# A change to a kernel

A Trainium2 kernel in raw Bass. Each change is traced through the code before it is run; then its result is given, and at the end why.

## The inputs

From the reference program:

~~~python
D_MODEL = 1024
BATCH = 1
SEQ = 512
DEPTH = 2
D_MIX = D_MODEL
N_DIRS = 2
DN_HEADS = 4
DN_DK = 128
DN_DV = 128
DN_KEY = DN_HEADS * DN_DK
DN_VAL = DN_HEADS * DN_DV
DN_CONV = 5
DN_CHUNK = 64
HY_WIDTH = D_MIX - DN_VAL
HY_ORDER = 2
HY_SHORT = 3
HY_EMB = 33
HY_FILTER_HIDDEN = 64
HY_DIRS = 2
HY_FAST_DECAY_PCT = 0.3
HY_SLOW_DECAY_PCT = 1.5
HY_DECAY_TARGET = 1e-2
D_FF = 2816
RMS_EPS = 1e-6
_O_Q = DN_KEY
_O_K = 2 * DN_KEY
_O_V = _O_K + DN_VAL
_O_Z = _O_V + DN_VAL
_O_B = _O_Z + N_DIRS * DN_HEADS
_O_A = _O_B + N_DIRS * DN_HEADS
D_IN = _O_A + 3 * HY_WIDTH
IN_SPLITS = (_O_Q, _O_K, _O_V, _O_Z, _O_B, _O_A)
N_MIXERS = 2
N_ATTN_LAYERS = (DEPTH + 1) // 2
N_POOL_LAYERS = DEPTH // 2
GRID_W = 64
EPS = 1e-6
HEAD_DIM = 64
N_HEADS = D_MODEL // HEAD_DIM
N_KV_HEADS = 4
GQA_GROUP = N_HEADS // N_KV_HEADS
Q_BLOCK = 128
ROPE_THETA = 10000.0
ROPE_PAIRS = HEAD_DIM // 4
QKV_DIM = (N_HEADS + 2 * N_KV_HEADS) * HEAD_DIM
POOL_WINDOWS = (2, 4, 8, 16)
MEM_LEN = 256
def setup_inputs(seed=0):
    out = dict(first_inputs(seed))
    for name, value in second_inputs(seed + 1).items():
        if name != "x":
            out[name + "_2"] = value
    return out
def setup_inputs(seed=0):
    import zlib
    import numpy as np
    out = dict(_drawn_inputs(seed))
    spreads = {}
    factors = {'ffn1_norm': 2.858,
     'dn_norm': 4.247,
     'hy_f_freq': 7.313,
     'hy_norm': 2.939,
     'ffn2_norm': 4.752,
     'attn_norm_2': 5.619,
     'attn_q_gain_2': 8.0,
     'attn_k_gain_2': 8.0,
     'xattn_norm_2': 7.494,
     'mem_norm_2': 5.213,
     'ffn_conv_b_2': 8.218,
     'pool_norm_2': 2.741,
     'pool_scale_2': 2.694,
     'ffn_norm_2': 3.156}
    for name, (base, spread) in spreads.items():
        noise = np.random.default_rng([zlib.crc32(name.encode()), seed]).standard_normal(out[name].shape)
        drawn = base * np.exp(spread * noise) if base else spread * noise
        out[name] = __import__('jax').numpy.asarray(drawn.astype(out[name].dtype))
    for name, factor in factors.items():
        out[name] = (out[name] * factor).astype(out[name].dtype)
    return out
~~~

## The kernel

This version passes the check below. Parts that the changes do not touch are left out, as marked.

~~~python
import math
from contextlib import ExitStack, contextmanager
import numpy as np
import concourse.bass as bass
from concourse import mybir
F32 = mybir.dt.float32
F32R = mybir.dt.float32r
ACT = mybir.ActivationFunctionType
ALU = mybir.AluOpType
AXIS = mybir.AxisListType
P = 128
T = 512
D = 1024
DEPTH = 2
KD = D // P
TT = T // P
# ... lines 17 to 21 left out
HY = 512
HYT = HY // P
ORDERS = 2
HY_CONV = 3
EMB = 33
HID = 64
# ... lines 28 to 32 left out
POOL_WINDOWS = (2, 4, 8, 16)
# ... lines 34 to 59 left out
    def sem(self, what):
        if what not in self.made:
            self.made[what] = self.sems.enter_context(self.nc.semaphore(f"{self.name}_{what}"))
        return self.made[what]
# ... lines 64 to 88 left out
    def sem(self, what):
        return self.stage.sem(self.prefix + what)
class Steps:
    def __init__(self, eng, sem):
        self.eng, self.sem, self.count, self.base = eng, sem, 0, 0
    def then_wait(self, ins):
        ins.then_inc(self.sem, 1)
        self.count += 1
        self.eng.wait_ge(self.sem, self.base + self.count)
    @contextmanager
    def loop(self, i, turns, per_turn):
        before, self.base, self.count = self.base + self.count, self.base + self.count + i * per_turn, 0
# ... lines 101 to 116 left out
class Early:
    def __init__(self, nc, ctx, m, name, src, first, slots=(0, 1), kind=None, ahead=AHEAD):
        self.nc, self.m, self.src, self.first, self.slots, self.kind = nc, m, src, first, slots, kind
# ... lines 120 to 123 left out
    def load(self, sp, S, turns=None):
# ... lines 125 to 132 left out
    def split_act(self, act, S, used=None, slot=0):
# ... lines 134 to 138 left out
    def split_dve(self, dve, S, slot=0):
# ... lines 140 to 143 left out
    def second_act(self, act, S, used=None):
        if self.kind in ("pairs", "rows"):
            self.split_act(act, S, used, 1)
    def second_dve(self, dve, S):
        if self.kind in ("pairs", "rows"):
            self.split_dve(dve, S, 1)
    def products(self, pe, S, mean=None):
# ... lines 151 to 164 left out
        elif self.kind == "rows":
# ... lines 166 to 181 left out
    def out_products(self, pe, S, slot, j, tiles=range(KD // 2, KD), start=True):
# ... lines 183 to 188 left out
class Ring:
# ... lines 190 to 195 left out
    def loads(self, sp, S, src, first, turns, base, width=UNIT):
# ... lines 197 to 201 left out
    def begin_act(self, act, nc, S):
        act.sem_inc(S.sem("w_hi0"), 1)
        if self.early.kind is not None:
            act.sem_inc(S.sem("w_hi1"), 1)
# ... lines 206 to 208 left out
    def begin_dve(self, dve, nc, S):
        dve.sem_inc(S.sem("w_split0"), 1)
        if self.early.kind is not None:
            dve.sem_inc(S.sem("w_split1"), 1)
        else:
            self.split_dve(dve, nc, S, 1, 0)
    def split_act(self, act, nc, S, slot, turn, width=UNIT):
# ... lines 216 to 218 left out
    def split_dve(self, dve, nc, S, slot, turn, width=UNIT):
# ... lines 220 to 225 left out
def square_dve(nc, m, steps, d, done=None):
    steps.then_wait(nc.vector.tensor_tensor(m.sq[:, :], m.x[:, d, :], m.x[:, d, :], ALU.mult))
    last = nc.vector.tensor_tensor(m.ssq[:, :], m.ssq[:, :], m.sq[:, :], ALU.add)
# ... lines 229 to 240 left out
def refine_rsqrt(nc, steps, y, root, square, tmp, eps=EPS):
    steps.then_wait(nc.vector.reciprocal(y, root))
    steps.then_wait(nc.vector.tensor_tensor(tmp, y, y, ALU.mult))
    steps.then_wait(nc.vector.scalar_tensor_tensor(tmp, square, eps, tmp, op0=ALU.add, op1=ALU.mult))
# ... lines 245 to 253 left out
def residual_dve(dve, nc, m, S, steps, d, psum, scale, gain, free=None):
# ... lines 255 to 257 left out
    if free is not None:
        dve.sem_inc(free, 1)
# ... lines 260 to 265 left out
def pair_pe(pe, nc, m, S, ring, i, base, x_tiles, first=None, free="pair_free", after=None, bank=0, slots=(0, 1)):
# ... lines 267 to 280 left out
def free_banks(dve, S, free="pair_free"):
    for slot in range(2):
        dve.sem_inc(S.sem(f"{free}{slot}"), 1)
# ... lines 284 to 339 left out
def gated_ffn(nc, m, early, name, w_pair, pair_first, w_down, down_first, scale, own_gain, gain, then, inner=None):
# ... lines 341 to 348 left out
    with Stage(nc, name) as S:
# ... lines 350 to 533 left out
        def _(dve):
# ... lines 535 to 537 left out
            for b in range(2):
                dve.sem_inc(S.sem(f"down_free{b}"), 1)
# ... lines 540 to 544 left out
            def gated_plain(slot, i):
# ... lines 546 to 550 left out
                dve.sem_inc(S.sem(f"banks_free{slot}"), 1)
# ... lines 552 to 669 left out
def conv_ffn(nc, m, early, name, w_pair, pair_first, w_down, down_first, scale, gain, then, conv_column):
# ... lines 671 to 673 left out
    with Stage(nc, name) as S:
# ... lines 675 to 749 left out
        def _(dve):
# ... lines 751 to 754 left out
            for b in range(2):
                dve.sem_inc(S.sem(f"down_free{b}"), 1)
            inverse_dve(dve, nc, m, S, steps)
            def turn(i, next_width):
                for slot in range(2):
# ... lines 760 to 769 left out
                    dve.sem_inc(S.sem(f"banks_free{slot}"), 1)
# ... lines 771 to 822 left out
        last = nc.tensor.matmul(m.bank[7][:, at + t:at + t + 1], ssq[:, t * P:(t + 1) * P], m.inv_d[:, 0:1],
                                start=True, stop=True)
# ... lines 825 to 830 left out
def rows_pe(pe, nc, m, S, ring, turn, banks, x_tile, tiles, waits=None, ahead=0):
    for slot in range(2):
        pe.wait_ge(S.sem(f"w_split{slot}"), turn + 1)
        for t, k4 in [(t, k4) for k4 in range(4) for t in range(tiles)] if slot == 0 else \
# ... lines 835 to 846 left out
            if k4 == 3:
                last.then_inc(S.sem(f"rows{slot}"), 1)
def attention(nc, m, io, early, gain, out_early, then):
# ... lines 850 to 864 left out
    with ExitStack() as ctx:
        o_region(nc, ctx, m, "a")
        with Stage(nc, "attn") as S:
# ... lines 868 to 883 left out
            ident = S.sb("ident", [P, P], F32R)
# ... lines 885 to 921 left out
            def _(pe):
                def rows(c, t, slot, first=0):
# ... lines 924 to 929 left out
                    last.then_inc(S.sem(f"rows{slot}"), 1)
# ... lines 931 to 933 left out
                for t in range(TT):
                    rows(0, t, 0, AHEAD_ROWS)
                weights_of(0, 1)
                for t in range(TT):
                    rows(0, t, 1)
                pe.wait_ge(S.sem("inverted"), 1)
                weights_of(1, 0)
                for t in range(TT):
                    rows(1, t, 0)
                weights_of(1, 1)
                for t in range(TT):
                    rows(1, t, 1)
                    if t == 1:
                        pe.wait_ge(S.sem("row_lo"), TT)
                        pe.wait_ge(S.sem("v_out"), TT)
                        for kv in range(A_KV):
                            for tt in range(TT):
                                src = k_rot[:, tt, kv, 0:2, :].rearrange("p two d -> p (two d)")
                                last = nc.tensor.matmul(m.bank[kv][:, tt * P:(tt + 1) * P], src, ident[:, :],
                                                        start=True, stop=True)
                            last.then_inc(S.sem("k_turned"), 1)
                for kv in range(A_KV):
                    pe.wait_ge(S.sem("k_moved"), kv + 1)
                    for tt in range(TT):
                        src = k_rot[:, tt, kv, 2:4, :].rearrange("p two d -> p (two d)")
                        last = nc.tensor.matmul(m.bank[kv][:, tt * P:(tt + 1) * P], src, ident[:, :],
# ... lines 960 to 962 left out
                for t in range(2):
                    pe.wait_ge(S.sem("k_moved"), A_KV + t + 1)
                    rows(2, t, 0)
                weights_of(2, 1)
                for t in range(2):
                    rows(2, t, 1)
                pe.wait_ge(S.sem("raw_out"), 1)
                rows(2, 2, 0)
                rows(2, 2, 1)
                def turn(h):
# ... lines 973 to 976 left out
                    for t in range(TT):
                        src = rot[:, h % 2, h // 2, t, :, :].rearrange("p two d -> p (two d)")
                        last = nc.tensor.matmul(m.bank[2][:, t * P:(t + 1) * P], src, ident[:, :], start=True, stop=True)
                    last.then_inc(S.sem("turned"), 1)
# ... lines 981 to 989 left out
                def turn_c(h):
# ... lines 991 to 993 left out
                    nc.tensor.transpose(m.bank[3][0:TT, 0:P], c_col[:, TT * h:TT * h + TT], m.ident[:, :])\
# ... lines 995 to 1017 left out
                for i in range(LAST):
                    if i + 1 < A_HEADS:
                        turn(i + 1)
                    for half in range(2):
# ... lines 1022 to 1028 left out
                        if i == 0:
                            if half == 0:
                                pe.wait_ge(S.sem("raw_out"), 2)
                            rows(2, 3, half)
# ... lines 1033 to 1037 left out
            def _(act):
# ... lines 1039 to 1078 left out
                nc.scalar.activation(ident[:, :], m.ident[:, :], ACT.Copy)
# ... lines 1080 to 1116 left out
                for i in range(LAST):
                    for half in range(2):
# ... lines 1119 to 1125 left out
                        if half == 0:
# ... lines 1127 to 1143 left out
                            if i in (A_HEADS, A_HEADS + 1):
                                slot = i - A_HEADS
                                out_early.split_act(act, S, (S.sem(f"rows{slot}"), 3 * TT), slot)
# ... lines 1147 to 1172 left out
            def _(dve):
# ... lines 1174 to 1256 left out
                def move_queries(h):
                    dve.wait_ge(S.sem("turned"), h + 1)
# ... lines 1259 to 1311 left out
def cross_attention(nc, m, io, i, early, gain, out_early, then):
# ... lines 1313 to 1315 left out
    with ExitStack() as ctx:
# ... lines 1317 to 1324 left out
        with Stage(nc, f"xproj{i}") as S:
# ... lines 1326 to 1352 left out
            def turned_bank(st):
                return m.bank[6 + st]
# ... lines 1355 to 1357 left out
            def _(pe):
# ... lines 1359 to 1399 left out
                def turn_weights(h):
# ... lines 1401 to 1405 left out
                    for st in range(MT):
                        for t in range(TT):
                            last = nc.tensor.transpose(turned_bank(st)[:, t * P:(t + 1) * P],
                                                       prob[:, h % 2, t, st * P:(st + 1) * P], m.ident[:, :])
                        last.then_inc(S.sem("turned"), 1)
# ... lines 1411 to 1451 left out
            def _(act):
# ... lines 1453 to 1457 left out
                def exponentials(h, halves=(0, 1)):
                    for half in halves:
                        act.wait_ge(S.sem("max_done"), 2 * h + half + 1)
                        if h >= 2:
                            act.wait_ge(S.sem("turned"), 2 * (h - 1))
# ... lines 1463 to 1466 left out
                def turned_out(h):
                    for st in range(MT):
                        act.wait_ge(S.sem("turned"), 2 * h + st + 1)
                        if h >= 2:
                            act.wait_ge(S.sem("o_done"), 2 * (h - 1))
                        nc.scalar.activation(prob_t[:, h % 2, st, :], turned_bank(st)[:, :], ACT.Copy)\
# ... lines 1473 to 1497 left out
                for c in range(2):
                    for slot in range(2):
                        act.wait_ge(S.sem(f"rows{slot}"), MT * (c + 1))
# ... lines 1501 to 1525 left out
            def _(dve):
# ... lines 1527 to 1546 left out
                nc.vector.tensor_tensor(m.diag[:, :, :], for_heads(m.ident[:, :], TT), over_heads(m.mem_rinv[:, 0:TT], P),
# ... lines 1548 to 1577 left out
                def turned_rests(h):
                    for st in range(MT):
                        dve.wait_ge(S.sem("turned_out"), 2 * h + st + 1)
                        nc.vector.tensor_tensor(prob_t_lo[:, h, st, :], turned_bank(st)[:, :],
# ... lines 1582 to 1643 left out
def pool_mixer(nc, m, io, i, early, gain, then):
    scale_column = column2(m, i, C2_SCALE)
    with Stage(nc, "pool") as S:
# ... lines 1647 to 1649 left out
        rows = S.sb("rows", [P, len(POOL_WINDOWS), TT, 2 * P])
# ... lines 1651 to 1657 left out
        def _(pe):
# ... lines 1659 to 1661 left out
            def windowed(g):
                pe.wait_ge(S.sem("scaled"), TT * (g + 1))
                pe.wait_ge(S.sem(f"band{g}"), 16)
                for j in range(2):
# ... lines 1666 to 1668 left out
                    for a, b, blocks in pool_segments():
                        for t in blocks:
                            at = a - (t * P - REACH)
                            last = nc.tensor.matmul(m.bank[4 + d % 3][:, a:b], rows[:, g, t, j * P:(j + 1) * P],
# ... lines 1673 to 1680 left out
            pe.sem_inc(S.sem("mapped"), 2)
# ... lines 1682 to 1689 left out
        def _(act):
            token_root_act(act, nc, m, S)
            act.wait_ge(S.sem("inverted"), 1)
            def scaled(g):
                act.wait_ge(S.sem("mapped"), g + 1)
                for t in range(TT):
                    nc.scalar.activation(rows[:, g, t, :], m.bank[2 * (g % 2) + t // 2][:, t % 2 * 2 * P:(t % 2 + 1) * 2 * P],
# ... lines 1697 to 1731 left out
def mixer_in(nc, m, early, io, L, qkv_t, z_t, hy_t, fold, hid, gates, taps):
    first = L * 14
    col = lambda at: m.cols[:, L * N_COLS + at:L * N_COLS + at + 1]
    with Stage(nc, f"mixin{L}") as S:
# ... lines 1736 to 1741 left out
        ba_t = place("ba_t", [16, T])
        sqs = place("sqs", [P, 4, T])
        feats, w1, w23, vec = place("feats", [EMB, T]), place("w1", [EMB, P]), place("w23", [HID, 2 * P]), place("vec", [P, 4])
# ... lines 1745 to 1747 left out
        half = T // 2
        folded = nc.alloc_sbuf_tensor_at(f"mixin{L}_folded", [P, 2, HYT, half], F32, offset=m.o_at)
        def bank_of(n):
            return m.bank[n % 4]
        @S.block.sync
        def _(sp):
            sp.dma_start(ba[:, :], io["w_ba"][L]).then_inc(S.sem("ba_loaded"), 16)
            for dst, src in ((feats[:, :], io["c_feats"]), (w1[:, :], io["hy_f_w1"][L]), (w23[:, :], io["hy_f_w23"][L]),
                             (vec[:, :], io["hy_f_vec"][L])):
# ... lines 1757 to 1770 stand in the diff
            values.pe = pe
            def pair(turn, first=None):
                def after(slot):
                    tile = 2 * (2 * turn + slot - 2)
                    if 0 <= tile < 2 * HEADS:
                        values.pe_squares(sqs, range(tile, tile + 2))
                pair_pe(pe, nc, m, S, ring, turn, 0, h_tile, first=first, after=after)
            def network(n):
                if n:
                    pe.wait_ge(S.sem("hidden"), n)
                    nc.tensor.matmul(m.bank[6][:, :], w23[:, (n - 1) * P:n * P], layer[0:HID, :], start=True, stop=True)\
# ... lines 1782 to 1795 left out
            for t in range(TT):
                last = nc.tensor.transpose(m.bank[5][:, t * 16:(t + 1) * 16], ba_t[:, t * P:(t + 1) * P],
                                           m.ident[0:16, 0:16])
            last.then_inc(S.sem("ba_turned"), 1)
# ... lines 1800 to 1804 left out
            network(1)
            pair(5)
            network(2)
            pair(6)
            pe.wait_ge(S.sem("sums_out"), 1)
            pe.wait_ge(S.sem("reduced"), 3)
            for n in range(4):
                pe.wait_ge(S.sem("folded_value"), n // 2 + 1)
                for c in range(HYT):
# ... lines 1814 to 1819 stand in the diff
            ring.begin_act(act, nc, S)
            root_act(act, nc, m, S)
            act.wait_ge(S.sem("ba_loaded"), 16)
            nc.scalar.activation(ba_hi[:, :], ba[:, :], ACT.Copy).then_inc(S.sem("ba_hi"), 1)
            def finish(n):
                if n < 12:
                    act.wait_ge(S.sem("convolved"), n + 1)
                    nc.scalar.activation(qkv_t[:, n, :], mid[:, n % 4, :], ACT.Silu).then_inc(S.sem("qkv_out"), 1)
                    if n < 2 * HEADS:
# ... lines 1829 to 1835 left out
            def sine(n):
# ... lines 1837 to 1839 left out
                else:
                    half = T // 2
                    nc.scalar.activation(hid[0:HID, :], arg[0:HID, :], ACT.Sin)
                    nc.scalar.activation(hid[HID:P, 1:half], arg[HID:P, half:T - 1], ACT.Sin)
                    nc.scalar.activation(hid[HID:P, half:T], arg[HID:P, 0:half], ACT.Sin)
# ... lines 1845 to 1876 left out
        def _(dve):
            steps = Steps(dve, S.sem("dve_steps"))
            values.dve = dve
            ring.begin_dve(dve, nc, S)
            free_banks(dve, S)
            inverse_dve(dve, nc, m, S, steps)
            dve.wait_ge(S.sem("ba_hi"), 1)
            nc.vector.tensor_tensor(ba_lo[:, :], ba[:, :], ba_hi[:, :].bitcast(F32), ALU.subtract)\
                .then_inc(S.sem("ba_split"), 1)
            def tap(dst, src, shift, weight):
# ... lines 1887 to 1893 stand in the diff
                    for i, (shift, w) in enumerate(((-2, 0), (-1, 1), (1, 3), (2, 4))):
                        last = tap(mid[:, n % 4, :], src, shift, col(C_DNCONV + DN_CONV * n + w))
                        if i < 3:
                            steps.then_wait(last)
                    last.then_inc(S.sem("convolved"), 1)
                elif n >= 16:
                    h = n - 16
                    dve.wait_ge(S.sem("mid_tap"), n - 3)
                    for shift, w in ((-1, 0), (1, 2)):
                        steps.then_wait(tap(hy_t[:, h, :], src, shift, col(C_HYCONV + HY_CONV * h + w)))
# ... lines 1904 to 1909 left out
                steps.then_wait(nc.vector.tensor_scalar(arg[:, :], m.bank[6][:, :], vec[:, n:n + 1], vec[:, 3:4],
                                                        ALU.add, ALU.mult))
                steps.then_wait(nc.vector.tensor_scalar(turns_[:, :], arg[:, :], 1 / (2 * math.pi), MAGIC, ALU.mult, ALU.add))
                steps.then_wait(nc.vector.tensor_scalar(turns_[:, :], turns_[:, :], -MAGIC, None, ALU.add))
                for part in (-TURN_HI, -TURN_LO):
                    steps.then_wait(nc.vector.scalar_tensor_tensor(arg[:, :], turns_[:, :], part, arg[:, :],
                                                                   op0=ALU.mult, op1=ALU.add))
                nc.vector.tensor_scalar(arg[:, :], arg[:, :], PI_BELOW, -PI_BELOW, ALU.min, ALU.max)\
                    .then_inc(S.sem("reduced"), 1)
# ... lines 1919 to 1924 stand in the diff
                    dve.wait_ge(S.sem("convolved"), min(n - 1, 12))
                nc.vector.tensor_tensor(dst, bank_of(n)[:, :], m.rb[:, :], ALU.mult).then_inc(S.sem("raw"), 1)
                if j:
                    dve.wait_ge(S.sem("raw"), n + 1)
                    dve.sem_inc(S.sem(f"pair_free{slot}"), 1)
                if n == 5:
                    dve.wait_ge(S.sem("ba_done"), 1)
                    nc.vector.tensor_tensor(ba_t[:, :], m.bank[4][0:16, :], m.rb[0:16, :], ALU.mult)\
                        .then_inc(S.sem("ba_out"), 1)
                if n in SINES:
# ... lines 1935 to 1942 stand in the diff
                        nc.vector.tensor_tensor(folded[:, i, :, :], hy_t[:, 0:HYT, 0:half],
                                                hy_t[:, 0:HYT, half:T][:, :, ::-1], op).then_inc(S.sem("folded_value"), 1)
                if n == 13:
                    values.dve_first(steps)
                if n == 14:
                    values.dve_lengths(steps)
                if n == 15:
# ... lines 1950 to 1956 stand in the diff
    N = 2 * HEADS * TT
    a, neg = gates.tmp[:, 0], gates.tmp[:, 1]
    def dve_first(steps):
        dtb = m.cols[:, L * N_COLS + C_DTB:L * N_COLS + C_DTB + 8].unsqueeze(1).broadcast_to([P, TT, 8])
        v.dve.wait_ge(S.sem("raw_gates"), 1)
        steps.then_wait(nc.vector.tensor_tensor(a, gates.raw[:, :, 8:16], dtb, ALU.add))
        steps.then_wait(nc.vector.tensor_scalar(neg, a, -1.0, None, ALU.mult))
        nc.vector.tensor_tensor(gates.tmp[:, 2], a, neg, ALU.min).then_inc(S.sem("minus_abs"), 1)
        v.dve.wait_ge(S.sem("minus_abs"), 1)
# ... lines 1966 to 1972 left out
        for to, beta in ((gates.beta_r, gates.beta), (gates.beta_r2, gates.beta_r)):
# ... lines 1974 to 1990 left out
    def act_raw(bank):
        v.act.wait_ge(S.sem("ba_turned"), 1)
# ... lines 1993 to 2042 left out
def delta_places(nc, m, L):
# ... lines 2044 to 2047 left out
    at = m.hy_at + TT * HY * 4
# ... lines 2049 to 2055 left out
def first_turn(nc, m, gates, made, qkv_t):
# ... lines 2057 to 2084 left out
        for l, b in enumerate(lanes):
            act.wait_ge(S.sem("gap_signs"), l + 1)
            nc.scalar.activation(b.across[:, :, :], b.across[:, :, :], ACT.Exp)
            nc.scalar.activation(b.down[:, :, :], b.down[:, :, :], ACT.Exp, scale=-1.0)
    def pe_keys(pe, S):
        for l, b in enumerate(lanes):
            pe.wait_ge(S.sem("gaps"), l + 1)
            for h in range(HEADS):
                k = qkv_t[:, HEADS + h, b.chunk * P:(b.chunk + 1) * P]
# ... lines 2094 to 2099 stand in the diff
        def placed(name, shape):
            at = (nc.sbuf_base + 31) // 32 * 32
            return S.sb(name, shape), at
        table = S.sb("dft", [P, DFT_COLS])
        spec, spec_at = placed("spec", [P, ORDERS, 2, TT, HY])
        w, fade = taps_from
        w_at, fade_at = m.w_raw_at, m.w_raw_at + UNIT * 4
        assert nc.sbuf_base <= m.w_raw_at
        def view(at, n, width):
# ... lines 2109 to 2114 left out
        size = 2 * TT * HY * 4
        both = over("both", [P, ORDERS, 2, TT, HY], m.o_at)
        prod = [over(f"prod{o}", [P, 2, TT, HY], m.o_at, o * size) for o in range(ORDERS)]
        rows = over("rows", [P, ORDERS, TT, HY], m.hy_at, HYT * T * 4)
        z = fold[:, :, :, :].rearrange("p a t c -> p (a t) c")
        skip = over("skip", [1, ORDERS * HY], spec_at)
        gates_back = over("gates_back", [P, 2 * HYT, half], spec_at, size + 2 * HYT * half * 4)
        tmp = over("tmp", [P, 4, HY], fade_at)
        odd_part = over("odd_part", [P, 2, HY], w_at)
# ... lines 2124 to 2130 stand in the diff
            for i in range(3):
                sp.dma_start(table[:, 2048 * i:2048 * (i + 1)], io["c_dft"][:, 2048 * i:2048 * (i + 1)])\
                    .then_inc(S.sem(f"dft{i}"), 16)
        @S.block.gpsimd
        def _(pool):
            nc.gpsimd.tensor_copy(gates_back[:, :, :], hy_t[:, HYT:3 * HYT, half:T][:, :, ::-1])\
# ... lines 2137 to 2156 stand in the diff
                        last = nc.tensor.matmul(bank[:, :], m.ident[0:1, :], skip[:, o * HY:(o + 1) * HY],
                                                start=False, stop=True)
                last.then_inc(S.sem("taps"), 1)
# ... lines 2160 to 2166 stand in the diff
                                                (lag_cos, lag_sin)[part][:, t, f * P:(f + 1) * P],
                                                both[:, o, part, t, :], start=(t % 2 == 0), stop=(t % 2 == 1))
                    last.then_inc(S.sem(("even_lags", "odd_lags")[odd]), 1)
            def forward(o, f):
                n = o * TT + f
                if n >= 2:
                    pe.wait_ge(S.sem("multiplied"), n - 1)
                for part, table_ in enumerate((plus, minus)):
                    for t in range(2):
                        last = nc.tensor.matmul(m.bank[4 + 2 * (n % 2) + part][:, :], table_[:, t, f * P:(f + 1) * P],
                                                fold[:, (part + ODD[f]) % 2, t, :], start=(t == 0), stop=(t == 1))
                last.then_inc(S.sem("forward"), 1)
            def backward(o, *tiles):
# ... lines 2180 to 2185 stand in the diff
                                pe.wait_ge(S.sem("multiplied"), o * TT + f + 1)
                            i = (part + ODD[f]) % 2
                            last = nc.tensor.matmul(m.bank[2 * t + part][:, :],
# ... lines 2189 to 2205 stand in the diff
                if k == 2:
                    pe.wait_ge(S.sem("combined"), 2 * TT)
                spectrum(0, k)
            pe.wait_ge(S.sem("dft1"), 16)
            forward(0, 0)
            forward(0, 1)
            spectrum(1, 0)
            forward(0, 2)
            spectrum(1, 1)
# ... lines 2215 to 2221 stand in the diff
            for f in range(TT):
                if f == 1:
                    pe.wait_ge(S.sem("spectrum_out"), 8)
                forward(1, f)
            backward(1, 0)
            turn0.pe_spread(pe, S)
            backward(1, 1)
# ... lines 2229 to 2237 stand in the diff
                if n >= 2:
                    act.wait_ge(S.sem("spectrum_out"), n - 1)
                nc.scalar.activation(odd_lags[:, n % 2, :], lag_bank(n, 1)[:, :], ACT.Copy)\
                    .then_inc(S.sem("odd_out"), 1)
            odd_moved(0)
            odd_moved(1)
            for n in range(2, 7):
                odd_moved(n)
            for o in range(ORDERS):
                if o:
                    odd_moved(7)
                for t in range(2):
                    act.wait_ge(S.sem("convolved1"), 2 * o + t + 1)
                    if o:
                        act.wait_ge(S.sem("unfolded"), t + 1)
                    nc.scalar.activation(odd_part[:, t, :], m.bank[2 * t + 1][:, :], ACT.Copy)\
                        .then_inc(S.sem("odd_part"), 1)
            turn0.act_grown(act, S)
# ... lines 2256 to 2269 stand in the diff
                even, odd = lag_bank(n, 0)[:, :], odd_lags[:, n % 2, :]
                dve.wait_ge(S.sem("odd_out"), n + 1)
                dve.wait_ge(S.sem("even_lags"), n + 1)
                at_f, at_mirror = (spec[:, o, part, tile, :] for tile in (f, f + 2))
                nc.vector.tensor_tensor(at_f, even, odd, ALU.add)
                a, b = (even, odd) if part == 0 else (odd, even)
                nc.vector.tensor_tensor(at_mirror, a, b, ALU.subtract).then_inc(S.sem("spectrum_out"), 1)
            def multiply(o, f):
                n = o * TT + f
# ... lines 2279 to 2288 left out
            def gated(o, *tiles):
                for t in tiles or range(2):
# ... lines 2291 to 2297 left out
                    for i in range(2):
                        dst = tmp[:, 2 + i, :] if o == 0 else z[:, t + 2 * i, :]
                        last = nc.vector.tensor_tensor(dst, tmp[:, i, :], rows[:, o, t + 2 * i, :], ALU.mult)
# ... lines 2301 to 2312 left out
            dve.wait_ge(S.sem("spectrum_out"), 4)
            dve.wait_ge(S.sem("rows_out"), 8)
# ... lines 2315 to 2323 left out
            dve.wait_ge(S.sem("spectrum_out"), 8)
# ... lines 2325 to 2331 left out
def delta_rule(nc, m, L, z_t, qkv_t, hy_rows, gates, made, then):
    with Stage(nc, f"delta{L}", settle=True) as S:
        def over(name, at):
            return nc.alloc_sbuf_tensor_at(f"delta{L}_" + name, [P, HEADS, T], F32, offset=m.o_at + at)
        sqs, both = over("sqs", 0), over("both", KD * T * 4)
# ... lines 2337 to 2362 left out
        def sem(what, l):
            return S.sem(f"{what}{l}")
# ... lines 2365 to 2398 left out
        def _(pe):
# ... lines 2400 to 2408 left out
            def turn(bank, src, stop_sem):
                for h in range(HEADS):
                    last = nc.tensor.transpose(bank[:, h * P:(h + 1) * P], src[:, h, :], m.ident[:, :])
# ... lines 2412 to 2473 left out
            def hy_turned(c):
                pe.wait_ge(S.sem("hy_scaled"), TT)
                for t in range(TT):
                    last = nc.tensor.transpose(hy_bank[c][:, t * P:(t + 1) * P], hy_rows[:, t, c * P:(c + 1) * P],
                                               m.ident[:, :])
# ... lines 2479 to 2592 left out
        def _(act):
# ... lines 2594 to 2637 left out
            def squares(n):
                for l in range(DIRS):
                    wait("o_out", l, n)
                    nc.scalar.activation(sqs[:, :, tokens(chunk(l, n))], both[:, :, tokens(chunk(l, n))], ACT.Square)\
                        .then_inc(sem("squared", l), 1)
            def hy_root():
                act.wait_ge(S.sem("hy_summed"), TT)
                nc.scalar.activation(stat[:, 1, :], stat[:, 0, :], ACT.Sqrt, scale=1.0 / HY, bias=m.eps[:, 0:1])\
# ... lines 2646 to 2698 left out
        def _(dve):
# ... lines 2700 to 2760 left out
            def first_factor(n):
                for l, b in enumerate(lanes):
                    wait("x_moved", l, n)
                    nc.vector.tensor_tensor(b.p[0][:, :, :], for_heads(m.ident[:, :]), b.x[:, :, :], ALU.subtract)\
# ... lines 2765 to 2779 left out
            def state(n):
# ... lines 2781 to 2791 left out
                for l, b in enumerate(lanes):
                    wait("o_done", l, n)
                    o = both[:, :, tokens(chunk(l, n))]
# ... lines 2795 to 2799 left out
            def gated(n, l):
                wait("o_out", l, n)
                t = tokens(chunk(l, n))
                nc.vector.scalar_tensor_tensor(z_t[:, :, t], both[:, :, t], norm_weight, z_t[:, :, t],
# ... lines 2804 to 2811 left out
            def inverse(n):
# ... lines 2813 to 2815 left out
                for l in range(DIRS):
                    nc.vector.tensor_tensor(diag[l][:, :, :], for_heads(m.ident[:, :]),
# ... lines 2818 to 2829 left out
            def hy_inverse():
                dve.wait_ge(S.sem("hy_root"), 1)
                steps.then_wait(nc.vector.tensor_scalar(stat[:, 3, :], stat[:, 0, :], 1.0 / HY, None, ALU.mult))
                refine_rsqrt(nc, steps, stat[:, 2, :], stat[:, 1, :], stat[:, 3, :], m.rtmp[:, 8:8 + TT])
                dve.sem_inc(S.sem("hy_inverse"), 1)
# ... lines 2835 to 2888 left out
def persistent(nc, ctx):
# ... lines 2890 to 2911 left out
    m.ident = sb("ident", [P, P])
# ... lines 2913 to 2933 left out
    m.bank = [ctx.enter_context(nc.psum_tensor(f"bank{b}", [P, T], F32)) for b in range(8)]
# ... lines 2935 to 2942 left out
def begin(nc, m, io, gain, then):
    with Stage(nc, "begin") as S:
# ... lines 2945 to 2951 left out
        def _(sp):
# ... lines 2953 to 2962 left out
            sp.dma_start(m.ident[:, :], io["c_ident"]).then_inc(S.sem("consts"), 16)
# ... lines 2964 to 3043 left out
def final_norm(nc, m, name, which, out):
    with Stage(nc, name, settle=True) as S:
# ... lines 3046 to 3059 left out
        def _(dve):
            steps = Steps(dve, S.sem("dve_steps"))
            token_inverse_dve(dve, nc, m, S, steps)
            nc.vector.tensor_tensor(m.diag[:, :, :], for_heads(m.ident[:, :], TT), over_heads(m.rinv[:, 0:TT], P),
# ... lines 3064 to 3069 left out
def mixer(nc, m, io, L, early, gain, out_early, then):
    with ExitStack() as ctx:
# ... lines 3072 to 3077 left out
        gates.sum, gates.last, gates.to_end = sb("sum", [P, TT, 8]), sb("last", [P, TT, 8]), sb("to_end", [P, TT, 8])
# ... lines 3079 to 3085 left out
        with ExitStack() as inner:
# ... lines 3087 to 3089 left out
            fold = nc.alloc_sbuf_tensor_at(f"mix{L}_fold", [P, 2, 2, HY], F32, offset=m.hy_at)
            made = delta_places(nc, m, L)
            taps = (nc.alloc_sbuf_tensor_at(f"mix{L}_taps_w", [P, 2, ORDERS * HY], F32, offset=m.w_raw_at),
                    nc.alloc_sbuf_tensor_at(f"mix{L}_fade", [P, TT, HY], F32, offset=m.w_raw_at + UNIT * 4))
            mixer_in(nc, m, early, io, L, qkv_t, z_t, hy_t, fold, m.sq, gates, taps)
            hy_rows = hyena(nc, m, io, L, hy_t, fold, m.sq, taps, first_turn(nc, m, gates, made, qkv_t))
# ... lines 3096 to 3098 left out
def program(nc, io, out):
    with ExitStack() as ctx:
# ... lines 3101 to 3105 left out
        for L in range(DEPTH):
# ... lines 3107 to 3115 left out
            else:
                qkv = early("qkv", "w_qkv", 0, kind="rows")
# ... lines 3118 to 3156 left out
def _constants():
# ... lines 3158 to 3183 left out
    deltas = np.abs(np.linspace(math.log(1e-2) / 1.5, math.log(1e-2) / 0.3, HY, dtype=f32))
    fwd = np.exp(-t * deltas).astype(f32)
    c["c_fade"] = fwd[lags].reshape(TT, P, HY).transpose(1, 0, 2)
    c["c_back"] = np.tile(np.exp(deltas / f32(T - 1)), (HID, ORDERS)).astype(f32)
# ... lines 3188 to 3201 left out
def _layout(i):
    f32 = np.float32
    a = dict(_constants())
    both = range(DEPTH)
    a["x_t"] = _features(i["x"][0])
    a["mem_t"] = _features(i["mem_2"][0])
    a["w_gu1"] = np.concatenate([_gate_up(i["ffn1_w_gate"][l], i["ffn1_w_up"][l]) for l in both])
    a["w_gu2"] = np.concatenate([_gate_up(i["ffn2_w_gate"][l], i["ffn2_w_up"][l]) for l in both])
    a["w_gu3"] = np.concatenate([_gate_up(i["ffn_w_up_2"][l][:, :D_FF], i["ffn_w_up_2"][l][:, D_FF:]) for l in both])
    a["w_down1"] = np.concatenate([_halves(i["ffn1_w_down"][l]) for l in both])
    a["w_down2"] = np.concatenate([_halves(i["ffn2_w_down"][l]) for l in both])
    a["w_down3"] = np.concatenate([_halves(i["ffn_w_down_2"][l]) for l in both])
    w = i["w_in"]
    a["w_in"] = np.concatenate([_pairs(np.concatenate([w[l][:, :2048], w[l][:, 2064:]], 1)) for l in both])
    a["w_ba"] = np.stack([w[l][:, 2048:2064].reshape(KD, P, 16).transpose(1, 0, 2).reshape(P, KD * 16) for l in both])
    a["w_out"] = np.concatenate([_pairs(i["w_out"][l]) for l in both])
# ... lines 3218 to 3220 left out
    a["hy_f_wout"] = i["hy_f_wout"].reshape(DEPTH, HID, DIRS, ORDERS * HY).transpose(0, 2, 1, 3)
    a["hy_skip"] = i["hy_skip"].reshape(DEPTH, 1, ORDERS * HY)
    cols1 = np.concatenate([np.concatenate([
# ... lines 3224 to 3228 left out
        np.broadcast_to(i["dn_dt_bias"][l].reshape(1, 8), (P, 8))], 1) for l in both], 1)
    mix = (i["attn_norm_2"][0], i["pool_norm_2"][0])
    cols2 = np.concatenate([np.concatenate([
# ... lines 3232 to 3234 left out
        .reshape(4, 2, NF, P).transpose(3, 2, 1, 0).reshape(P, -1)], 1) for l in both], 1)
# ... lines 3236 to 3244 left out
    a["w_xattn"] = np.concatenate([x for l in both for x in (
        _pairs(i["xattn_w_q_2"][l]), _rows(i["xattn_w_kv_2"][l][:, D:]), _pairs(i["xattn_w_kv_2"][l][:, :D]))])
    a["w_xattn_o"] = np.concatenate([_pairs(i["xattn_w_o_2"][l]) for l in both])
# ... lines 3248 to 3254 left out
    io = {k: nc.dram_tensor("in_" + k, v.shape, F32, kind="ExternalInput").ap() for k, v in arrays.items()}
# ... lines 3256 to 3260 left out
~~~

## The check

Each version is built for the chip and then run in the instruction-level simulator with its race detector on. The run must end, and the outputs must be finite and agree with the reference within bounds. A version can fail by a data race, a semaphore race, a deadlock, NaN or inf, wrong values, a read of memory that it has not written, or a refusal by the build. The simulator fills memory that was never written with NaN and refuses most reads of bytes that still belong to an earlier tile. The race detector takes semaphore waits and drains, with what follows from them, as order. Queue order serves between TensorE's matmuls and transposes, except in the row-tile case below; on another engine it does not order a compute instruction's write after an earlier compute instruction's read, whatever the distance. It also counts as data races, when nothing orders them, two engines on one PSUM bank and 32-partition quadrant, reads included; two matmuls from different row tiles of one tiling mode into one bank and quadrant; and two Pool instructions in which different Q7 cores both read or both write the same 16 partitions, the cores being counted from each operand's start partition. A wait on an engine's compute instruction covers its earlier compute instructions. Most reads of SBUF or PSUM bytes last written under another tensor's name are refused, padding included.

## Change 1, to the kernel above

~~~diff
--- before.py
+++ after.py
@@ -1757,14 +1757,17 @@
                 sp.dma_start(dst, src).then_inc(S.sem("net_loaded"), 16)
             sp.dma_start(m.masks[:, :, :, :], io["c_masks"]).then_inc(S.sem("masks"), 16)
             ring.loads(sp, S, io["w_in"], first + 2, 6, 1)
+            sp.wait_ge(S.sem("ba_turned"), 1)
+            sp.dma_start(ba_t[0:1, :], io["hy_skip"][L][:, 0:HY]).then_inc(S.sem("skip_loaded"), 16)
             w, fade = taps
             sp.wait_ge(S.sem("w_split0"), 7)
             for dst, src in ((w[0:HID, 0, :], io["hy_f_wout"][L][0]), (w[HID:P, 0, :], io["hy_f_wout"][L][1]),
                              (w[0:HID, 1, :], io["hy_f_wout"][L][0]), (w[HID:P, 1, :], io["c_back"])):
                 sp.dma_start(dst, src).then_inc(S.sem("taps_loaded"), 16)
             sp.wait_ge(S.sem("w_split1"), 7)
-            sp.dma_start(fade[:, :, :], io["c_fade"]).then_inc(S.sem("taps_loaded"), 16)
-            sp.wait_ge(S.sem("taps_loaded"), 80)
+            sp.dma_start(fade[:, :, :], io["c_fade"]).then_inc(S.sem("fade_loaded"), 16)
+            sp.wait_ge(S.sem("taps_loaded"), 64)
+            sp.wait_ge(S.sem("fade_loaded"), 16)
         @S.block.tensor
         def _(pe):
             h_tile = lambda k: (m.h_hi[:, k, :], m.h_lo[:, k, :])
@@ -1814,6 +1817,9 @@
                     last = nc.tensor.transpose(m.bank[4 + n][:, c * P:(c + 1) * P],
                                                folded[:, n // 2, c, n % 2 * P:(n % 2 + 1) * P], m.ident[:, :])
                 last.then_inc(S.sem("value_turned"), 1)
+            pe.wait_ge(S.sem("w_ready"), 1)
+            pe.wait_ge(S.sem("skip_loaded"), 16)
+            first_tap(nc, m, hid, taps[0], ba_t[0:1, :])
         @S.block.scalar
         def _(act):
             values.act = act
@@ -1887,7 +1893,12 @@
                 a, b = max(0, -shift), T - max(0, shift)
                 return nc.vector.scalar_tensor_tensor(dst[:, a:b], src[:, a + shift:b + shift], weight, dst[:, a:b],
                                                       op0=ALU.mult, op1=ALU.add)
-            def taps(n):
+            def tap_weights():
+                w = taps[0]
+                dve.wait_ge(S.sem("taps_loaded"), 64)
+                steps.then_wait(nc.vector.tensor_tensor(w[HID:P, 0, :], w[HID:P, 0, :], w[HID:P, 1, :], ALU.mult))
+                nc.vector.tensor_scalar(w[HID:P, 1, :], w[HID:P, 0, :], -1.0, None, ALU.mult).then_inc(S.sem("w_ready"), 1)
+            def conv_taps(n):
                 src = raw[:, n % 2, :]
                 if n < 12:
                     dve.wait_ge(S.sem("mid_tap"), n + 1)
@@ -1919,6 +1930,9 @@
             nc.vector.memset(hid[HID:P, 0:1], 0.0)
             for n in range(28):
                 turn, slot, j = n // 4, n // 2 % 2, n % 2
+                if n == 27:
+                    conv_taps(26)
+                    tap_weights()
                 dve.wait_ge(S.sem(f"w_used{slot}" if j else f"tile_done{slot}"), turn + 1)
                 dst = z_t[:, n - 12, :] if 12 <= n < 16 else raw[:, n % 2, :]
                 if n >= 2:
@@ -1935,8 +1949,8 @@
                     reduce(SINES.index(n))
                 if n == 20:
                     values.dve_last(steps)
-                if n:
-                    taps(n - 1)
+                if 0 < n < 27:
+                    conv_taps(n - 1)
                 if n == 20:
                     dve.wait_ge(S.sem("qkv_out"), 12)
                     for i, op in enumerate((ALU.add, ALU.subtract)):
@@ -1950,7 +1964,7 @@
                     values.dve_softplus(steps)
                 if j and turn < 6:
                     ring.split_dve(dve, nc, S, slot, turn + 1)
-            taps(27)
+            conv_taps(27)
 def gate_values(nc, m, S, gates, L):
     v = Group()
     n = gates.norm
@@ -2094,6 +2108,14 @@
                 nc.tensor.matmul(b.ahead[:, h * P:(h + 1) * P], k, k, start=True, stop=True)
     v.dve_steps, v.dve_gaps, v.pe_spread, v.pe_keys, v.act_grown = dve_steps, dve_gaps, pe_spread, pe_keys, act_grown
     return v
+def tap_bank(m, n, i):
+    return m.bank[i if n == 0 else 4 + 2 * (n % 2) + i]
+def first_tap(nc, m, hid, w, skip):
+    for i in range(2):
+        out = tap_bank(m, 0, i)[:, :]
+        nc.tensor.matmul(out, hid[:, 0:P], w[:, i, 0:HY], start=True, stop=False)
+        nc.tensor.matmul(out, m.ident[0:1, :], skip, start=False, stop=True)
+TURNED = (4, 5, 8, 9, 6, 7, 10, 11)
 def hyena(nc, m, io, L, hy_t, fold, hid, taps_from, turn0):
     with Stage(nc, f"hyena{L}", settle=True) as S:
         half = T // 2
@@ -2124,7 +2146,9 @@
         odd_lags = m.normed
         SPEC = [(f, part) for f in range(2) for part in range(2)]
         def lag_bank(n, odd):
-            return m.bank[(4 if n == 7 else 0) + 2 * (n % 2) + odd]
+            return m.bank[(2 if n == 6 else 6 if n == 7 else 2 * (n % 2)) + odd]
+        def turned_bank(i):
+            return m.bank[2 + i % 4]
         @S.block.sync
         def _(sp):
             sp.dma_start(skip[:, :], io["hy_skip"][L]).then_inc(S.sem("skip_loaded"), 16)
@@ -2137,20 +2161,23 @@
                 .then_inc(S.sem("turned_back"), 1)
         @S.block.tensor
         def _(pe):
-            def turned(n):
+            def turned(i):
+                n = TURNED[i]
+                if i >= 4:
+                    pe.wait_ge(S.sem("rows_out"), i - 3)
                 for c in range(HYT):
                     if n % TT < 2:
                         src = hy_t[:, n // TT * HYT + c, n % TT * P:(n % TT + 1) * P]
                     else:
                         src = gates_back[:, (n // TT - 1) * HYT + c, (n % TT - 2) * P:(n % TT - 1) * P]
-                    last = nc.tensor.transpose(m.bank[n % 8][:, c * P:(c + 1) * P], src, m.ident[:, :])
+                    last = nc.tensor.transpose(turned_bank(i)[:, c * P:(c + 1) * P], src, m.ident[:, :])
                 last.then_inc(S.sem("rows_turned"), 1)
             def taps(n):
                 o, t = n // TT, n % TT
                 if n >= 2:
                     pe.wait_ge(S.sem("combined"), n - 1)
                 for i in range(2):
-                    bank = m.bank[4 + 2 * (n % 2) + i]
+                    bank = tap_bank(m, n, i)
                     last = nc.tensor.matmul(bank[:, :], hid[:, t * P:(t + 1) * P], w[:, i, o * HY:(o + 1) * HY],
                                             start=True, stop=(t != 0))
                     if t == 0:
@@ -2160,7 +2187,7 @@
             def spectrum(o, k):
                 n, (f, part) = 4 * o + k, SPEC[k]
                 if n >= 2:
-                    pe.wait_ge(S.sem("spectrum_out"), n - 1)
+                    pe.wait_ge(S.sem("spectrum_out"), n if n == 6 else n - 1)
                 for odd in (1, 0):
                     for t in (2 * odd, 2 * odd + 1):
                         last = nc.tensor.matmul(lag_bank(n, odd)[:, :],
@@ -2180,6 +2207,8 @@
                 for t in tiles or range(2):
                     if o:
                         pe.wait_ge(S.sem("unfolded"), t + 1)
+                    else:
+                        pe.wait_ge(S.sem("spectrum_out"), 7 if t else 5)
                     for part in (1, 0):
                         for f in range(TT):
                             if t == 0 and part == 1:
@@ -2189,17 +2218,18 @@
                                                     (plus_back, minus_back)[i][:, f, t * P:(t + 1) * P],
                                                     prod[o][:, i, f, :], start=(f == 0), stop=(f == TT - 1))
                         last.then_inc(S.sem(f"convolved{part}"), 1)
-            for n in range(TT, 3 * TT):
-                if n == 6:
+            pe.sem_inc(S.sem("taps"), 1)
+            for i in range(2 * TT):
+                if i == 4:
                     pe.wait_ge(S.sem("turned_back"), 1)
-                turned(n)
-            pe.wait_ge(S.sem("w_ready"), 1)
-            pe.wait_ge(S.sem("skip_loaded"), 16)
-            pe.wait_ge(S.sem("rows_out"), 4)
-            for n in range(2 * TT):
+                turned(i)
+            for n in range(1, 2 * TT):
+                if n == 2:
+                    pe.wait_ge(S.sem("rows_out"), 8)
+                if n == TT:
+                    pe.wait_ge(S.sem("skip_loaded"), 16)
                 taps(n)
             pe.wait_ge(S.sem("dft0"), 16)
-            pe.wait_ge(S.sem("rows_out"), 8)
             for k in range(4):
                 if k == 0:
                     pe.wait_ge(S.sem("combined"), TT)
@@ -2215,7 +2245,6 @@
             forward(0, 3)
             spectrum(1, 2)
             pe.wait_ge(S.sem("dft2"), 16)
-            pe.wait_ge(S.sem("spectrum_out"), 7)
             backward(0)
             spectrum(1, 3)
             pe.wait_ge(S.sem("folded"), 2)
@@ -2229,9 +2258,9 @@
             turn0.pe_keys(pe, S)
         @S.block.scalar
         def _(act):
-            for n in range(TT, 3 * TT):
-                act.wait_ge(S.sem("rows_turned"), n // TT * TT)
-                nc.scalar.activation(rows[:, n // TT - 1, n % TT, :], m.bank[n % 8][:, :], ACT.Copy)\
+            for i, n in enumerate(TURNED):
+                act.wait_ge(S.sem("rows_turned"), i + 1)
+                nc.scalar.activation(rows[:, n // TT - 1, n % TT, :], turned_bank(i)[:, :], ACT.Copy)\
                     .then_inc(S.sem("rows_out"), 1)
             def odd_moved(n):
                 act.wait_ge(S.sem("odd_lags"), n + 1)
@@ -2256,14 +2285,11 @@
         @S.block.vector
         def _(dve):
             steps = Steps(dve, S.sem("dve_steps"))
-            steps.then_wait(nc.vector.tensor_tensor(w[HID:P, 0, :], w[HID:P, 0, :], w[HID:P, 1, :], ALU.mult))
-            nc.vector.tensor_scalar(w[HID:P, 1, :], w[HID:P, 0, :], -1.0, None, ALU.mult).then_inc(S.sem("w_ready"), 1)
             def combine(n):
                 o, t = n // TT, n % TT
                 dve.wait_ge(S.sem("taps"), n + 1)
                 for i in range(2):
-                    last = nc.vector.tensor_tensor(both[:, o, i, t, :], m.bank[4 + 2 * (n % 2) + i][:, :], fade[:, t, :],
-                                                   ALU.mult)
+                    last = nc.vector.tensor_tensor(both[:, o, i, t, :], tap_bank(m, n, i)[:, :], fade[:, t, :], ALU.mult)
                 last.then_inc(S.sem("combined"), 1)
             def spectrum(o, k):
                 n, (f, part) = 4 * o + k, SPEC[k]
~~~

### Trace

1. The diff, hunk by hunk.
- mixer_in sync: a DMA of `hy_skip[L][:, 0:HY]` into `ba_t[0:1, :]` after `ba_turned`; the fade load moves to its own semaphore, `taps_loaded` now ends at 64, `fade_loaded` at 16.
- mixer_in tensor: waits on `w_ready` and `skip_loaded`, then `first_tap` into banks 0 and 1.
- mixer_in vector: `taps` becomes `conv_taps`; `tap_weights` is added; at n = 27 `conv_taps(26)` and `tap_weights()` run first; the later call is limited to 0 < n < 27.
- New helpers `tap_bank`, `first_tap`, `TURNED`.
- hyena: `lag_bank` and new `turned_bank` (banks 2 to 5).
- hyena tensor: `turned(i)` in `TURNED` order with `rows_out` waits; `taps` through `tap_bank`; `spectrum` wait `n` for n = 6; `backward(0)` waits; a `sem_inc` of `taps`; moved waits.
- hyena scalar: the row copies wait `rows_turned >= i + 1` instead of `n // TT * TT`.
- hyena vector: the weight multiply leaves; `combine` reads `tap_bank`.

2. The skip DMA: who else holds `ba_t`? Vector writes it at n = 5 (`ba_out`), TensorE reads it in the four transposes, and the last of those increments `ba_turned`. SP waits for that, so the overwrite follows the read. The source is [1, 512] of [1, 1024] and the destination [1, T] = [1, 512]. TensorE waits `skip_loaded >= 16`, the full count, and the bytes carry the name `ba_t`. What else `place` may put there is left out.

3. `w_ready` at n = 27: does it close a cycle? SP loads the four weight pieces after `w_split0 >= 7`, which Vector gives at n = 21 (`j and turn < 6`, turn 6). `ba_turned` comes before pair 5. Vector waits `taps_loaded >= 64`, the sum of four DMAs, so no part count satisfies it. `conv_taps(26)` waits `mid_tap >= 23`, which rests on the raw tile 26 already written. No wait leads back to Vector's n = 27. Calls run 0..25, then 26, then 27, so none is lost. The closure `taps[0]` now reaches the outer tuple because the local function was renamed.

4. Banks 0 and 1 under `first_tap`: `bank_of(24)` is bank 0 and `bank_of(25)` is bank 1. Vector reads both before `tap_weights`, and a wait on its later instruction covers them. Tiles 26 and 27 use banks 2 and 3. `start=True` covers the bank first and the skip matmul adds, as the Trainium skill's PSUM page describes for an accumulation group. `hid` must also be finished by ScalarE's last `sine`; its place relative to the `mid_tap` instructions is left out, so this rests on unseen lines.

5. Taps in hyena. `sem_inc(taps, 1)` stands for tap 0, then n = 1..7 raise it to 8; `combine(n)` waits n + 1. Tap 1 uses banks 6 and 7, tap 2 banks 4 and 5 after `rows_out >= 8`, and tap 3 banks 6 and 7 after `combined >= 2`. Skip is needed again at n = 4, where the wait sits. These counts agree.

6. Lag banks: n = 0..5 alternate (0,1) and (2,3); n = 6 uses (2,3), n = 7 uses (6,7). Spectrum 6 follows n = 5 in the same pair, hence the wait `spectrum_out >= 6`. `backward(0)` takes banks 0, 1 after count 5 (n = 4 read) and banks 2, 3 after count 7 (n = 6 read). That closes for these reads.

7. Row turning, PSUM side: i = 0..3 go to banks 2, 3, 4, 5; i = 4 reuses bank 2 after `rows_out >= 1`; i = 7 reuses bank 5 after `rows_out >= 4`. ScalarE copies in the same order. The banks are properly guarded.

8. Row turning, SBUF side: where does ScalarE write? `rows = over("rows", [P, ORDERS, TT, HY], m.hy_at, HYT * T * 4)`. That begins 4 * 512 * 4 = 8192 bytes past `m.hy_at` and is 2 * 4 * 512 * 4 = 16384 bytes long. `fold`, the turned value, occupies exactly the first 8192 bytes. `hy_t` has indices h = n - 16 = 0..11 of T floats each, 24576 bytes per partition. The allocation line of `hy_t` is left out, but `m.hy_at`, the value part replaced by `fold`, and the offset of HYT tiles all place it at `m.hy_at`. Row (o, t) then covers `hy_t[:, HYT + 4 * o + t, 0:512]`.

9. Question: is every source read before its bytes are overwritten? In the old version ScalarE waited `rows_turned >= 4` for o = 0 and 8 for o = 1. Four turns of one order, two of them after `turned_back`, were complete before any row of that order was written. That wait protected all of the order's gate tiles and Pool's copy.

10. New first trip: `turned(0)`, n = 4, reads `hy_t[:, 4 + c, 0:128]` for c = 0..3 and gives `rows_turned` 1. ScalarE waits 1 and writes `rows[:, 0, 0, :]`, that is `hy_t[:, 4, 0:512]`. `turned(1)`, n = 5, reads `hy_t[:, 4 + c, 128:256]`; at c = 0 these are bytes inside that write. TensorE has no wait before i = 4, and ScalarE waited only for turn 0. Nothing orders the two.

11. A middle trip: i = 2, n = 8 gives 3; ScalarE writes `rows[:, 1, 0, :]` = `hy_t[:, 8, :]`, while `turned(3)`, n = 9, reads `hy_t[:, 8, 128:256]`. The same overlap. The last trips, i = 4..7, read `gates_back`, which lies elsewhere, and are not hit directly.

12. Pool too: its `tensor_copy` reads `hy_t[:, HYT:3 * HYT, half:T]` and raises `turned_back`. ScalarE's first row writes `hy_t[:, 4, 256:512]` after TensorE's turn 0, which has not waited for `turned_back`; TensorE waits for it only at i = 4. The write is unordered with Pool's read as well. The Trainium skill's architecture overview says that engines run in parallel and only semaphores create the dependency.

13. Weighing. The fault met first is the ScalarE row write over gate tiles that TensorE and Pool still have to read. It is unordered on every schedule, at i = 0. If the write lands first, the late read would meet bytes of another name, or wrong values would follow, but the missing order itself is the earlier and more certain finding. The `hid` ordering in step 4 is the lesser doubt. The remaining risk to this forecast is the unseen placement of `hy_t`. The forecast is a data race.

Verdict before the run: it fails with a data race (chance of passing: 9 in 100).

### Result

The version read memory that it had not written, or went out of bounds.

~~~text
RuntimeError: Attempt to read data for sbuf tensor mix0_hy_t (id: 65) accessed memory that's potentially conflicting with
  - hyena0_rows_3134 (line 2136, 
~~~

## Trying a fix

Steps 9 to 12 found it: `mix0_hy_t` (id 65) is read after `hyena0_rows_3134` took its bytes; the message is cut after line 2136. ScalarE must wait for both direct turns of an order and Pool's copy; waiting there leaves TensorE free, and rows 0 and 2 need it.

~~~diff
--- before.py
+++ after.py
@@ -2259,6 +2259,7 @@
         @S.block.scalar
         def _(act):
+            act.wait_ge(S.sem("turned_back"), 1)
             for i, n in enumerate(TURNED):
-                act.wait_ge(S.sem("rows_turned"), i + 1)
+                act.wait_ge(S.sem("rows_turned"), i + 2 if i in (0, 2) else i + 1)
                 nc.scalar.activation(rows[:, n // TT - 1, n % TT, :], turned_bank(i)[:, :], ACT.Copy)\
                     .then_inc(S.sem("rows_out"), 1)
~~~

Order 0 is now written after turns 4 and 5, order 1 after turns 8 and 9, and both after Pool's copy. Turns 6, 7, 10 and 11 read `gates_back`. No cycle appears: TensorE makes four turns before it waits for `rows_out`, and Pool's copy waits for nothing. The remaining risk is tap 0, whose plain `sem_inc` of `taps` relies on the stage boundary to order the matmuls, and the left-out order of `hid`. Chance of passing: 80 in 100.

The patched version passed the check.

The run confirms that the version passes with the added wait and the two raised counts, and with tap 0 and `first_tap` untouched; it was not run on a chip. The patch cures the fault. It gives up the copy of rows 0 and 2 one turn earlier, and any copy beside Pool's read. `turned_back` and the raised counts were not tested apart. Like the trace, the try rests on the left-out placement of `hy_t`.

## Why change 1 failed

The deciding rule is from the check's text: most reads of bytes last written under another tensor's name are refused. The message as printed does not name the reader.

The original kernel's ScalarE wait, `n // TT * TT`, asked for 4 turns before order 0 and 8 before order 1. TensorE awaited `turned_back` before n = 6, so that one wait covered Pool's read as well.

A chip could be harmed too (not run): the Trainium skill's architecture overview calls unsynced concurrent access to the same memory a real hazard, and these gate values could be replaced before they are read.

The trace in hindsight. Steps 8 to 12 reach the cause, and their byte and tile counts hold. Step 13 chose the wrong class: "the missing order itself is the earlier and more certain finding". It ranked the race first although the refusal comes at the read itself.

Step 8 had already found the two names, and step 13 even mentions that the late read "would meet bytes of another name", then ranks it second. ScalarE's first copy waited for only four transposes and not for Pool's copy, which spans 8 × 256 = 2048 elements per partition, so a late read was possible.

Step 3's "turn 6" at n = 21 is loose: there `turn` is 5 and the argument is `turn + 1` = 6. Step 9's "two of them after `turned_back`" holds for order 0 only: all four turns of order 1 came after that wait. The doubt about `hid` in step 4 proved no fault in the check: the patched version leaves `first_tap` in place.

To carry over. When a wait for a whole batch becomes a wait per item, check every remaining reader of the bytes that each item's output overlays, other engines included. If the output carries another tensor's name, weigh the refused late read as well as the race.
